# A change to a kernel

A Trainium2 kernel in Tile. Each change is traced through the code before it is run; then its result is given, and at the end why.

## The inputs

From the reference program:

~~~python
D_MODEL = 1024
BATCH = 1
SEQ = 1024
DEPTH = 1
HEAD_DIM = 64
NSA_HEADS = 8
NSA_KV_GROUPS = 2
NSA_WIDTH = NSA_HEADS * HEAD_DIM
CMP_STRIDE = 16
CMP_BLOCK = 2 * CMP_STRIDE
CMP_HIDDEN = 128
SLC_BLOCK = 64
SLC_TOPN = 16
NSA_WINDOW = 512
SLC_QUERY_BLOCK = 64
SWA_HEADS = 4
SWA_KV_HEADS = 2
SWA_WIDTH = SWA_HEADS * HEAD_DIM
SWA_WINDOW = 128
RWKV_HEADS = 4
RWKV_WIDTH = RWKV_HEADS * HEAD_DIM
DECAY_LORA = 64
ICLR_LORA = 64
VRES_LORA = 32
RWKV_SHIFT_WIDTH = 3 * RWKV_WIDTH + DECAY_LORA + ICLR_LORA
N_BRANCHES = 3
QUERY_BLOCK = 128
NORM_EPS = 1e-6
GN_EPS = 64e-5
NEG_INF = -1e30
FORCE = 1e9
F32 = jnp.float32
N_IN = sum(size for _, size in IN_SEGMENTS)
kernel_name = "hybrid_nsa_swa_rwkv7_gated_parallel"
_first_inputs = setup_inputs
_narrow_inputs = setup_inputs
~~~

The reference program's inputs, by name, type and shape:

~~~text
x: float32 [1, 1024, 1024]
norm_g: float32 [1, 1024]
w_in: float32 [1, 1024, 6808]
b_merge: float32 [1, 3, 1024]
cmp_pe_k: float32 [1, 32, 64]
cmp_w1_k: float32 [1, 2048, 128]
cmp_w2_k: float32 [1, 128, 64]
cmp_pe_v: float32 [1, 32, 64]
cmp_w1_v: float32 [1, 2048, 128]
cmp_w2_v: float32 [1, 128, 64]
swa_sinks: float32 [1, 4]
rwkv_mu: float32 [1, 896]
rwkv_w0: float32 [1, 256]
rwkv_w2: float32 [1, 64, 256]
rwkv_a0: float32 [1, 256]
rwkv_a2: float32 [1, 64, 256]
rwkv_k_k: float32 [1, 256]
rwkv_k_a: float32 [1, 256]
rwkv_r_k: float32 [1, 4, 64]
rwkv_ln_w: float32 [1, 256]
rwkv_ln_b: float32 [1, 256]
rwkv_v0: float32 [0, 256]
rwkv_v1: float32 [0, 256, 32]
rwkv_v2: float32 [0, 32, 256]
proj_a: float32 [1, 512, 1024]
proj_b: float32 [1, 256, 1024]
proj_c: float32 [1, 256, 1024]
w_out: float32 [1, 1024, 1024]
final_g: float32 [1024]
~~~

## The kernel

This version passes the check below. Parts that the changes do not touch are left out, as marked.

~~~python
import math
from contextlib import ExitStack
import concourse.bass as bass
import concourse.tile as tile
from concourse import mybir
from concourse._compat import with_exitstack
from concourse.masks import make_identity
F32 = mybir.dt.float32
F32R = mybir.dt.float32r
BF16 = mybir.dt.bfloat16
AF = mybir.ActivationFunctionType
OP = mybir.AluOpType
AX = mybir.AxisListType
PSUM = bass.MemoryType.PSUM
P = 128
T = 1024
D = 1024
KT = D // P
NH = 512
NB = T // P
CH = 64
NCH = T // CH
HB = CH // 2
G_LORA = (5200, 7440)
G_KK = (3870, 9360)
G_GM = (1390, 840)
G_BK = (600, 600)
G_UV = (190, 280)
G_INV = (15000, 16500)
G_P1 = (1680, 2800)
G_CH = (640, 1040)
G_GN = (2500, 3250)
G_V, G_CM = 5600, 2880
G_Q, G_SCORE, G_OWN, G_FIRST, G_LAST = (1510, 90, 1110), (500, 950, 950), 390, (780, 1390, 1330), (480, 1140, 700)
TB, LATE = 6, 4
CP = 1
WR, WB = 512, 2
G_0, WP, PSP = 0, 1, 0
START = "x:0 wa:0-2 x:1 wa:2-8 k0:0-2 x:2 k0:2-8 x:3 z6 x:4 x:5 x:6 x:7"
SE = 0
RQ = 512
ORDER = (0, 1, 2, 3, 4, 5, 6, 7)
PB, NMB, LAG = 6, 4, 6
NEG = -1e30
LINE = 64
NORM_EPS = 1e-6
GN_EPS = 64e-5
DEC = math.exp(-0.5)
OFF = dict(a_q=0, kv_cmp=512, kv_slc=768, kv_win=1024, gate=1280, a_z=1304, b_q=1816,
           b_kv=2072, b_z=2328, c_shift=2584, c_z=3480, merge=3736)
W_TILES, W_COLS = {}, []
def _tile(name, *ranges):
    W_TILES[name] = len(W_COLS)
    W_COLS.append(ranges)
_tile("wa", (OFF["c_shift"] + 768, 128))
for _p in range(2):
    for _i, _n in enumerate("rkv"):
# ... lines 58 to 76 left out
V_COLS = [(OFF["kv_slc"] + 128, 64), (OFF["kv_win"] + 128, 64),
          (OFF["kv_slc"] + 192, 64), (OFF["kv_win"] + 192, 64),
          (OFF["b_kv"] + 128, 128), (OFF["gate"], 24)]
NV = sum(n for _, n in V_COLS)
VSET = {("slc", 0): 0, ("win", 0): 1, ("slc", 1): 2, ("win", 1): 3, ("b", 0): 4, ("b", 1): 5}
VEC = dict(norm_g=0, b_merge=8, mu_wa=32, mu_r=33, mu_k=35, mu_v=37, w0=39, a0=41, k_k=43,
           k_a=45, r_k=47, ln_w=49, ln_b=51)
NVEC = 53
class Stream:
    def __init__(self):
        self.tasks = []
        self.open = False
        self.due = 0.0
    def add(self, *gens):
        self.tasks += gens
    def run(self, ns):
        self.due += ns
        while self.due > 0 and self.tasks:
            self.open = True
            try:
                self.due -= next(self.tasks[0])
            except StopIteration:
                self.tasks.pop(0)
                self.open = False
    def first(self, *gens):
        i = int(self.open)
        self.tasks[i:i] = gens
    def need(self, *gens):
        while any(g in self.tasks for g in gens):
            dense(self.tasks.pop(0))
            self.open = False
    def finish(self):
        if self.open:
            dense(self.tasks.pop(0))
            self.open = False
    def drain(self):
        self.run(1e12)
def dense(gen):
    for _ in gen:
        pass
def lined(pool, cols, **kw):
    n = LINE // 4
    return pool.tile([P, (cols + n - 1) // n * n], F32, **kw)[:, 0:cols]
@with_exitstack
def trunk(ctx, tc, a, out):
    nc = tc.nc
    pe, act, dve, pool = nc.tensor, nc.scalar, nc.vector, nc.gpsimd
    cst = ctx.enter_context(tc.tile_pool(name="cst", bufs=1))
    edge = ctx.enter_context(tc.tile_pool(name="edge", bufs=1, side="right"))
    rowok = edge.tile([P, 8], F32, name="rowok")[:, 0:1]
    xh_stack = ctx.enter_context(ExitStack())
    xhp = xh_stack.enter_context(tc.tile_pool(name="xh", bufs=1, side="right"))
    wst = ctx.enter_context(tc.tile_pool(name="wst", bufs=2))
    pj_stack = ctx.enter_context(ExitStack())
    gst = pj_stack.enter_context(tc.tile_pool(name="gst", bufs=2))
    pj = pj_stack.enter_context(tc.tile_pool(name="pj", bufs=2, space=PSUM))
    vec = lined(cst, NVEC, name="vec")
    nc.scalar.dma_start(vec, a["vec"])
    eps = lined(cst, 2, name="eps")
    dve.memset(eps[:, 0:1], NORM_EPS)
    dve.memset(eps[:, 1:2], GN_EPS)
    def col(name, i=0, t=vec):
        return t[:, VEC[name] + i:VEC[name] + i + 1]
    def split_w(src, n):
        hi, lo = wst.tile([P, n], F32R, name="wh"), wst.tile([P, n], F32R, name="wl")
        if not isinstance(src, list):
            src = [src[:, i:i + WR] for i in range(0, n, WR)]
        c1 = 0
        for piece in src:
            c = slice(c1, c1 + piece.shape[-1])
            c1 = c.stop
            load_w(wst.tile([P, WR], F32, name="wr", bufs=WB)[:, 0:piece.shape[-1]], piece, hi[:, c], lo[:, c])
        return hi, lo
    def load_w(raw, src, hi, lo):
        nc.sync.dma_start(raw, src)
        act.activation(hi, raw, AF.Copy)
        weng[0].tensor_sub(lo, raw, hi.bitcast(F32))
    weng = [dve]
    x_hi = xhp.tile([P, KT, T], F32R, name="x_hi")
    x_lo = xhp.tile([P, KT, T], F32R, name="x_lo")
    ident = cst.tile([P, P], F32, name="ident")
    make_identity(nc, ident)
    def mm3(ps, lhs, rhs, n):
        cost = max(107.0, ps.shape[-1] / 2.4)
        for k in range(n):
            lh, ll = lhs(k)
            rh, rl = rhs(k)
            pe.matmul(ps, lh, rh, start=k == 0, stop=False)
            yield cost
            pe.matmul(ps, lh, rl, start=False, stop=False)
            yield cost
            pe.matmul(ps, ll, rh, start=False, stop=k == n - 1)
            yield cost
    def weights(name):
        return [w.rearrange("p (k n) -> p k n", k=KT) for w in split_w(a["w"][W_TILES[name]], KT * P)]
    def product(hi, lo, ts, ps):
        return mm3(ps, lambda k: (hi[:, k], lo[:, k]), lambda k: (x_hi[:, k, ts], x_lo[:, k, ts]), KT)
    def project(name, evac, w=None):
        hi, lo = w or weights(name)
        for h in range(2):
            ts = slice(h * NH, (h + 1) * NH)
            ps = pj.tile([P, NH], F32, name="pj")
            yield from product(hi, lo, ts, ps)
            evac(h, ts, ps)
    y_scr = tc.dram_tile([2, P, T], F32, name="y_scr")
    o_scr = tc.dram_tile([3, 4, 64, T], F32, name="o_scr")
    z_scr = tc.dram_tile([8, P, T], F32, name="z_scr")
    g_scr = [[tc.dram_tile([2, P, T], F32, name=f"g_scr{b}{m}") for m in range(4)] for b in range(3)]
    def zgate(i):
        def evac(h, ts, ps):
            t = gst.tile([P, NH], F32, name="gs")
            act.activation(t, ps, AF.Tanh, scale=0.5)
            dve.scalar_tensor_tensor(t, t, 1.0, ps, op0=OP.add, op1=OP.mult)
            nc.sync.dma_start(z_scr[i, :, ts], t)
        return f"z{i}", evac
    def mgate(br, m):
        def evac(h, ts, ps):
            t = gst.tile([P, NH], F32, name="gs")
            act.activation(t, ps, AF.Tanh, bias=col("b_merge", 8 * br + m, hvec), scale=0.5)
            nc.sync.dma_start(g_scr[br][m // 2][m % 2, :, ts], t)
        return f"m{br}{m}", evac
    fill = Stream()
    hvec = lined(cst, NVEC, name="hvec")
    dve.tensor_scalar(hvec, vec, 0.5, None, op0=OP.mult)
    first = {}
    pj0_stack = ExitStack()
    pj0 = pj0_stack.enter_context(tc.tile_pool(name="pj0", bufs=1, space=PSUM))
    with tc.tile_pool(name="x0", bufs=1) as x0, tc.tile_pool(name="x0p", bufs=1, space=PSUM) as x0p:
        names, xrs = ("wa", "k0"), []
        ws = {n: [x0.tile([P, KT * P], F32R, name=f"w{i}{n}") for i in range(2)] for n in names}
        act.activation(lined(x0, 1, name="warm"), eps[:, 0:1], AF.Sqrt)
        for step in START.split():
            what, *c = step.split(":")
            if what == "x":
                xrs.append(x0.tile([P, D], F32, name="xr", bufs=6))
                nc.sync.dma_start(xrs[-1], a["x"][len(xrs) * P - P:len(xrs) * P])
            elif what in names:
                c0, c1 = [int(i) for i in c[0].split("-")]
                c = slice(c0 * P, c1 * P)
                load_w(x0.tile([P, (c1 - c0) * P], F32, name=f"raw{step}"), a["w"][W_TILES[what]][:, c], ws[what][0][:, c], ws[what][1][:, c])
            else:
                w6 = weights(what)
        for n in names:
            for h in range(2):
                first[n, h] = pj0.tile([P, NH], F32, name=f"p{n}{h}")
        def normalised(i):
            ts = slice(2 * i * P, 2 * i * P + 2 * P)
            for xr in xrs[2 * i:2 * i + 2]:
                ss = lined(x0, 2, name="ss", bufs=4)
                act.activation(x0.tile([P, D], F32, name="sq", bufs=2), xr, AF.Square, accum_out=ss[:, 0:1])
                act.activation(ss[:, 1:2], ss[:, 0:1], AF.Sqrt, bias=eps[:, 0:1], scale=1.0 / D)
                dve.reciprocal(ss[:, 1:2], ss[:, 1:2])
                dve.tensor_scalar(xr, xr, ss[:, 1:2], None, op0=OP.mult)
            for k2 in range(0, KT, 2):
                tr = x0p.tile([P, 2, 2, P], F32, name="tr", bufs=2)
                for j in range(2):
                    for b in range(2):
                        pe.transpose(tr[:, j, b], xrs[2 * i + b][:, (k2 + j) * P:(k2 + j + 1) * P], ident)
                for j in range(2):
                    k, t = k2 + j, tr[:, j].rearrange("p b t -> p (b t)")
                    act.activation(x_hi[:, k, ts], t, AF.Copy, scale=col("norm_g", k))
                    dve.scalar_tensor_tensor(x_lo[:, k, ts], t, col("norm_g", k), x_hi[:, k, ts].bitcast(F32),
                                             op0=OP.mult, op1=OP.subtract)
        def begun(i):
            h, o = divmod(i, 2)
            ts = slice(2 * i * P, 2 * i * P + 2 * P)
            for k in range(KT):
                for n in names:
                    ps = first[n, h][:, 2 * o * P:2 * o * P + 2 * P]
                    hi, lo = [w[:, k * P:(k + 1) * P] for w in ws[n]]
                    pe.matmul(ps, hi, x_hi[:, k, ts], start=k == 0, stop=False, skip_group_check=True)
                    pe.matmul(ps, lo, x_hi[:, k, ts], start=False, stop=False, skip_group_check=True)
                    pe.matmul(ps, hi, x_lo[:, k, ts], start=False, stop=k == KT - 1, skip_group_check=True)
        fill.add(project(*zgate(6), w6))
        normalised(0)
        for i in range(4):
# ... lines 253 to 255 left out
            if i == 1:
                fill.run(5000)
    identb = cst.tile([P, P], BF16, name="identb")
    pool.tensor_copy(identb, ident)
    blk1 = cst.tile([P, P], F32R, name="blk1")
    with tc.tile_pool(name="blk", bufs=1) as bp:
        blk0 = bp.tile([P, P], F32, name="blk0")
        pool.memset(blk0, 0.0)
        pool.memset(blk0[0:64, 0:64], 1.0)
        pool.memset(blk0[64:128, 64:128], 1.0)
        pool.tensor_copy(blk1, blk0)
    caus = cst.tile([P, P], BF16, name="caus")
    pool.memset(caus, 0.0)
    pool.affine_select(caus, caus, pattern=[[-1, P]], compare_op=OP.is_ge, fill=NEG, base=0,
                       channel_multiplier=1)
    cmpm = cst.tile([P, NB, 64], BF16, name="cmpm")
# ... lines 272 to 274 left out
    seen = cst.tile([P, P], F32, name="seen")
# ... lines 276 to 279 left out
    pool.affine_select(rowok, rowok, pattern=[[0, 1]], compare_op=OP.is_ge, fill=0.0, base=-31,
                       channel_multiplier=1)
    fill.add(*[project(*zgate(i)) for i in (7, 4, 5, 0, 1, 2, 3)])
    fill.add(*[project(*mgate(b, m)) for b in (2, 0, 1) for m in range(8)])
    rwkv(tc, a, first, pj0_stack, ident, blk1, vec, hvec, eps, col, project, fill, y_scr, z_scr)
    weng[0] = (dve, pool)[WP]
    attention(tc, a, gst, ident, identb, caus, seen, cmpm, rowok, project, mm3, x_hi, x_lo, fill, o_scr)
    fill.drain()
    weng[0] = dve
    pj_stack.close()
    xh_stack.close()
    finish(tc, a, out, eps, split_w, mm3, wst, y_scr, o_scr, z_scr, g_scr)
def rwkv(tc, a, first, pj0_stack, ident, blk1, vec, hvec, eps, col, project, fill, y_scr, z_scr):
    nc = tc.nc
    pe, act, dve, pool = nc.tensor, nc.scalar, nc.vector, nc.gpsimd
    with ExitStack() as st:
        big = st.enter_context(tc.tile_pool(name="rk", bufs=1))
        tmp = st.enter_context(tc.tile_pool(name="rkt", bufs=1))
        def t4(name):
            return tmp.tile([P, T], F32R if name in ("hi", "lo") else F32, name=name, tag="t4", bufs=9)
        def head_sums(ps, hi, lo):
            pe.matmul(ps, blk1, hi, start=True, stop=False)
            pe.matmul(ps, blk1, lo, start=False, stop=True)
        def lower(i, lo, x, hi):
            (dve, pool)[SE >> i & 1].tensor_sub(lo, x, hi.bitcast(F32))
        gmask = big.tile([P, 2, CH], F32, name="gmask")
        pool.memset(gmask, 1.0)
# ... lines 307 to 310 left out
        keep = big.tile([P, NCH, CH], BF16, name="keep")
        pool.memset(keep, 1.0)
        pool.memset(keep[:, :, 0:1], 0.0)
        wa2 = big.tile([P, 256], F32, name="wa2")
        nc.scalar.dma_start(wa2, a["wa2"])
        def shifted(name, mu, out_tile):
            z = lined(tmp, T + 1, name="z")
            pool.memset(z[:, 0:1], 0.0)
            def evac(h, ts, ps):
                act.activation(z[:, 1 + h * NH:1 + (h + 1) * NH], ps, AF.Copy)
            if (name, 0) in first:
                for h in range(2):
                    evac(h, slice(h * NH, (h + 1) * NH), first[name, h])
            else:
                fill.finish()
                dense(project(name, evac))
            d = t4("d")
            pool.tensor_sub(d, z[:, 0:T], z[:, 1:T + 1])
            dve.scalar_tensor_tensor(out_tile, d, mu, z[:, 1:T + 1], op0=OP.mult, op1=OP.add)
        wa = big.tile([P, T], F32, name="wa")
        shifted("wa", col("mu_wa"), wa)
        act.activation(wa[0:64], wa[0:64], AF.Tanh)
        xk0 = t4("xk")
        shifted("k0", col("mu_k", 0), xk0)
        pj0_stack.close()
        ps_g = st.enter_context(tc.tile_pool(name="rkg", bufs=4, space=PSUM))
        ps_c = st.enter_context(tc.tile_pool(name="rkc", bufs=1, space=PSUM))
        fill.run(G_0)
        for p in range(2):
            if p == 0:
                xk = xk0
            else:
                xk = t4("xk")
                shifted(f"k{p}", col("mu_k", p), xk)
            slw, ai = t4("lora"), t4("lora")
            psl = [[ps_g.tile([P, NH], F32, name="g") for h in range(2)] for j in range(2)]
            for h in range(2):
                for j in range(2):
                    rs = slice(64 * j, 64 * j + 64)
                    pe.matmul(psl[j][h], wa2[rs, p * P:(p + 1) * P], wa[rs, h * NH:(h + 1) * NH], start=True, stop=True)
            for j, (o, b) in enumerate(((slw, "w0"), (ai, "a0"))):
                for h in range(2):
                    act.activation(o[:, h * NH:(h + 1) * NH], psl[j][h], AF.Tanh, bias=col(b, p, hvec), scale=0.5)
            dve.tensor_scalar(slw, slw, 0.5 * DEC, 0.5 * DEC, op0=OP.mult, op1=OP.add)
            cl = t4("cl")
            dve.tensor_tensor_scan(cl, keep.rearrange("p c t -> p (c t)"), slw, 0.0, op0=OP.mult, op1=OP.add)
            dprev = slw
            pool.tensor_sub(dprev, cl, slw)
            act.activation(dprev, dprev, AF.Exp, scale=-1.0)
            dcum = t4("dcum")
            act.activation(dcum, cl, AF.Exp, scale=-1.0)
            act.activation(cl, cl, AF.Exp)
            dinv = cl
            fill.run(G_LORA[p])
            dve.tensor_scalar(ai, ai, 0.5, 0.5, op0=OP.mult, op1=OP.add)
            AR = big.tile([P, NCH, 2, CH], F32, name="AR")
            BK = big.tile([P, NCH, 2, CH], F32, name="BK")
            def c3(t):
                return t.rearrange("p (c t) -> p c t", t=CH)
            kk = t4("kk")
            dve.tensor_scalar(kk, xk, col("k_k", p), None, op0=OP.mult)
            sq = t4("sq")
            act.activation(sq, kk, AF.Square)
            sqh = t4("hi")
            for h in range(2):
                ts = slice(h * NH, (h + 1) * NH)
                act.activation(sqh[:, 0:NH], sq[:, ts], AF.Copy)
                lower(0, sqh[:, NH:], sq[:, ts], sqh[:, 0:NH])
                fill.run(G_KK[p] // 2)
                ps = ps_g.tile([P, NH], F32, name="g")
                head_sums(ps, sqh[:, 0:NH], sqh[:, NH:])
                act.activation(sq[:, ts], ps, AF.Sqrt)
            dve.tensor_scalar(sq, sq, 1e-12, None, op0=OP.max)
            for i in range(0, T, RQ):
                dve.reciprocal(sq[:, i:i + RQ], sq[:, i:i + RQ])
            dve.tensor_mul(kk, kk, sq)
            dve.tensor_mul(AR[:, :, 0], c3(kk), c3(dprev))
            dve.scalar_tensor_tensor(kk, kk, -1.0, ai, op0=OP.mult, op1=OP.mult)
            dve.tensor_mul(BK[:, :, 0], c3(kk), c3(dinv))
            dve.tensor_scalar(ai, ai, -1.0, col("k_a", p), op0=OP.add, op1=OP.mult)
            dve.scalar_tensor_tensor(xk, ai, 1.0, xk, op0=OP.add, op1=OP.mult)
            dve.tensor_mul(BK[:, :, 1], c3(xk), c3(dinv))
            dchunk = big.tile([P, NCH], F32, name="dchunk")
            dve.tensor_copy(dchunk, c3(dcum)[:, :, CH - 1])
            xr = t4("xr")
            shifted(f"r{p}", col("mu_r", p), xr)
            dve.tensor_mul(AR[:, :, 1], c3(xr), c3(dcum))
            dve.scalar_tensor_tensor(xr, xr, col("r_k", p), xk, op0=OP.mult, op1=OP.mult)
            xrl, xrh = t4("lo"), t4("hi")
            act.activation(xrh, xr, AF.Copy)
            lower(1, xrl, xr, xrh)
            xv = tmp.tile([P, CH + T], F32, name="xv")
            pool.memset(xv[:, 0:CH], 0.0)
            shifted(f"v{p}", col("mu_v", p), xv[:, CH:])
            GM = big.tile([P, NCH, 2, 2, CH], F32, name="GM")
            for c0 in range(0, NCH, 4):
                psm = [ps_g.tile([P, 4, P], F32, name="g") for _ in range(2)]
                for c in range(4):
                    for h in range(2):
                        hs = slice(64 * h, 64 * h + 64)
                        pe.matmul(psm[h][:, c], BK[hs, c0 + c].rearrange("p j t -> p (j t)"),
                                  AR[hs, c0 + c].rearrange("p j t -> p (j t)"), start=True, stop=True)
                for h in range(2):
                    dve.tensor_tensor(GM[:, c0:c0 + 4, h].rearrange("p c j t -> p c (j t)"), psm[h],
                                      gmask.rearrange("p j t -> p (j t)").unsqueeze(1).to_broadcast([P, 4, P]),
                                      op=OP.mult)
                fill.run(G_GM[p])
            scr = tc.dram_tile([2, NCH, 2, HB, HB], F32, name=f"scr{p}")
            scr2 = tc.dram_tile([2, 2, NCH, 2, HB, HB], F32, name=f"scr2{p}")
            for b in range(2):
                nc.sync.dma_start(scr[b].rearrange("c h s t -> s (c h) t"),
                                  GM[b * HB:(b + 1) * HB, :, :, 0, b * HB:(b + 1) * HB].rearrange(
                                      "s c h t -> s (c h) t"))
            bonus = t4("bonus")
            for h in range(2):
                ts = slice(h * NH, (h + 1) * NH)
                ps = ps_g.tile([P, NH], F32, name="g")
                head_sums(ps, xrh[:, ts], xrl[:, ts])
                dve.tensor_mul(bonus[:, ts], ps, xv[:, CH + h * NH:CH + (h + 1) * NH])
            UV = big.tile([P, NCH, 2, 64], F32, name="UV")
            for c0 in range(0, NCH, 4):
                ps = ps_g.tile([P, 4, P], F32, name="g")
                for c in range(4):
                    pe.transpose(ps[:, c], xv[:, (c0 + c) * CH:(c0 + c) * CH + P], ident)
                act.activation(UV[64:128, c0:c0 + 4].rearrange("p c h v -> p c (h v)"), ps[64:128], AF.Copy)
                fill.run(G_UV[p])
            At = big.tile([CH, NCH, 2, 64], F32, name="At")
            for c8 in range(0, NCH, 8):
                ps = ps_g.tile([P, 8, 64], F32, name="g")
# ... lines 440 to 445 left out
                for c0 in range(c8, c8 + 8, 4):
                    ps = ps_g.tile([P, 4, P], F32, name="g")
                    for c in range(4):
                        pe.transpose(ps[0:CH, c], AR[:, c0 + c, 0], ident)
                    act.activation(At[:, c0:c0 + 4].rearrange("p c h k -> p c (h k)"), ps[0:CH], AF.Copy)
                fill.run(2 * G_UV[p])
            BKt = big.tile([P, NCH, P], F32, name="BKt")
            for c0 in range(0, NCH, 4):
                bs = t4("bs")[:, 0:8 * CH].rearrange("p (c t) -> p c t", c=4)
                dve.tensor_mul(bs, BK[:, c0:c0 + 4].rearrange("p c j t -> p c (j t)"),
                               dchunk[:, c0:c0 + 4].unsqueeze(2).to_broadcast([P, 4, 2 * CH]))
                fill.run(G_BK[p])
                ps = ps_g.tile([P, 4, P], F32, name="g")
                for c in range(4):
                    pe.transpose(ps[:, c], bs[:, c], ident)
                act.activation(BKt[:, c0:c0 + 4], ps, AF.Copy)
            IV = big.tile([P, NCH, 2, CH], F32, name="IV", tag="BK")
            IV = IV.rearrange("p c j t -> p (c j t)")
            AI = IV[0:64, 0:HB * HB].rearrange("p (s t) -> p s t", t=HB)
            TI = IV[0:64, HB * HB:].rearrange("p (s t) -> p s t", t=HB)
# ... lines 466 to 479 left out
            TT = big.tile([CH, 2 * NCH, CH], F32, name="TT")
# ... lines 481 to 486 left out
            for q in range(2):
                ps = ps_g.tile([P, NCH, HB], F32, name="g")
# ... lines 489 to 492 left out
                ps = ps_g.tile([P, NCH, HB], F32, name="g")
# ... lines 494 to 498 left out
            TA = big.tile([CH, NCH, 2, 64], F32, name="TA", tag="BK")
            TAT = t4("TAT").rearrange("p (c t) -> p c t", t=CH)
            TB = t4("TB").rearrange("p (c t) -> p c t", t=CH)
            S = t4("S").rearrange("p (c v) -> p c v", v=64)
            pss = []
            for c8 in range(0, NCH, 8):
                psN = ps_c.tile([P, 8, 64], F32, name="psN", bufs=2)
                pss.append(psN)
                psT = ps_g.tile([P, 8, CH], F32, name="g")
# ... lines 508 to 511 left out
                for c0 in range(c8, c8 + 8, 4):
                    psA = ps_g.tile([P, 4, 2, 64], F32, name="g")
                    psU = ps_g.tile([P, 4, 2, 64], F32, name="g")
# ... lines 515 to 520 left out
                    act.activation(UV[0:64, c0:c0 + 4], psU[CH:P], AF.Copy)
                    fill.run(G_BK[p])
                psB = ps_g.tile([P, 8, 64], F32, name="g")
                for c in range(c8, c8 + 8):
# ... lines 525 to 528 left out
                for c in range(c8, c8 + 8):
                    for h in range(2):
                        hs = slice(64 * h, 64 * h + 64)
                        pe.matmul(psN[hs, c - c8], BKt[:, c, hs], UV[:, c, h], start=c == c8, stop=False,
                                  skip_group_check=True)
                fill.run(G_BK[p])
            pool.memset(S[:, 0], 0.0)
            Sb = big.tile([P, NCH, 2, 64], F32, name="Sb", tag="At")
            pool.memset(Sb[0:64, :, 1], 0.0)
            pool.memset(Sb[64:128, :, 0], 0.0)
            for c in range(NCH - 1):
                ps = pss[c // 8][:, c % 8]
                if c > 0:
                    for h in range(2):
                        hs = slice(64 * h, 64 * h + 64)
                        pe.matmul(ps[hs], TB[hs, c], S[hs, c], start=False, stop=True, skip_group_check=True)
                dve.scalar_tensor_tensor(S[:, c + 1], S[:, c], dchunk[:, c:c + 1], ps, op0=OP.mult, op1=OP.add)
                fill.run(G_CH[p])
            y = t4("y")
            z = t4("oz")
            nc.sync.dma_start(z, z_scr[6 + p])
            for c8 in range(0, NCH, 8):
                for h in range(2):
                    hs = slice(64 * h, 64 * h + 64)
                    act.activation(Sb[hs, c8:c8 + 8, h], S[hs, c8:c8 + 8], AF.Copy)
                ps = ps_g.tile([P, 4, P], F32, name="g")
# ... lines 555 to 558 left out
                for j in range(2):
                    u = UV[0:64, c8 + j:c8 + 8:2].rearrange("p c h v -> p c (h v)")
                    dve.tensor_add(u, u, ps[64 * j:64 * j + 64])
                fill.run(G_CH[p])
                psy = ps_g.tile([P, 8, CH], F32, name="g")
                for c in range(c8, c8 + 8):
                    for h in range(2):
                        hs = slice(64 * h, 64 * h + 64)
                        pe.matmul(psy[hs, c - c8], UV[:, c, h], GM[:, c, h, 1], start=True, stop=False)
                        pe.matmul(psy[hs, c - c8], Sb[:, c, h], AR[:, c, 1], start=False, stop=True)
                act.activation(y[:, c8 * CH:(c8 + 8) * CH], psy.rearrange("p c t -> p (c t)"), AF.Copy)
                fill.run(G_CH[p])
            for h in range(2):
                ts = slice(h * NH, (h + 1) * NH)
                ps = ps_g.tile([P, NH], F32, name="g")
                ys = t4("hi")
                act.activation(ys[:, NH:], y[:, ts], AF.Copy)
                lower(2, ys[:, 0:NH], y[:, ts], ys[:, NH:])
                head_sums(ps, ys[:, NH:], ys[:, 0:NH])
                dve.scalar_tensor_tensor(y[:, ts], ps, -1.0 / 64, y[:, ts], op0=OP.mult, op1=OP.add)
                ys, sq2 = t4("hi"), t4("sq")[:, 0:NH]
                act.activation(sq2, y[:, ts], AF.Square)
                act.activation(ys[:, NH:], sq2, AF.Copy)
                lower(3, ys[:, 0:NH], sq2, ys[:, NH:])
                fill.run(G_GN[p])
                ps = ps_g.tile([P, NH], F32, name="g")
                head_sums(ps, ys[:, NH:], ys[:, 0:NH])
                act.activation(sq2, ps, AF.Sqrt, bias=eps[:, 1:2], scale=1.0 / 64)
                for i in range(0, NH, min(NH, RQ)):
                    dve.reciprocal(sq2[:, i:i + RQ], sq2[:, i:i + RQ])
                dve.scalar_tensor_tensor(y[:, ts], y[:, ts], col("ln_w", p), sq2, op0=OP.mult, op1=OP.mult)
                dve.scalar_tensor_tensor(y[:, ts], y[:, ts], col("ln_b", p), bonus[:, ts], op0=OP.add, op1=OP.add)
                pool.tensor_mul(y[:, ts], y[:, ts], z[:, ts])
            nc.sync.dma_start(y_scr[p], y)
def attention(tc, a, gst, ident, identb, caus, seen, cmpm, rowok, project, mm3, x_hi, x_lo, fill, o_scr):
    nc = tc.nc
    pe, act, dve, pool = nc.tensor, nc.scalar, nc.vector, nc.gpsimd
    with ExitStack() as st:
        qk = st.enter_context(tc.tile_pool(name="qk", bufs=1))
        kv = st.enter_context(tc.tile_pool(name="kv", bufs=1))
        def queries(name):
            q = [qk.tile([P, T], F32R, name="q", bufs=4) for _ in range(2)]
            def evac(h, ts, ps):
                for i in range(2):
                    own, oth = slice(64 * i, 64 * i + 64), slice(64 - 64 * i, 128 - 64 * i)
                    act.activation(q[i][own, ts], ps[own], AF.Copy, scale=0.125)
                    dve.scalar_tensor_tensor(q[i][oth, ts], ps[own], 0.125, q[i][own, ts].bitcast(F32), op0=OP.mult,
                                             op1=OP.subtract)
            return q, project(name, evac)
        def keys(name):
            k = [[qk.tile([P, T], F32R, name="k", bufs=4) for _ in range(2)] for _ in range(2)]
            def evac(h, ts, ps):
                t = gst.tile([P, NH], F32, name="gs")
                act.activation(t, ps, AF.Copy)
                for i in range(2):
                    own, oth = slice(64 * i, 64 * i + 64), slice(64 - 64 * i, 128 - 64 * i)
                    act.activation(k[i][0][own, ts], t[own], AF.Copy)
                    act.activation(k[i][0][oth, ts], t[own], AF.Copy)
                    for o in (own, oth):
                        dve.tensor_sub(k[i][1][o, ts], t[own], k[i][0][own, ts].bitcast(F32))
            return k, project(name, evac)
        def qkeys(kname, *qnames):
            k, *gens = keys(kname)
            q = []
            for n in qnames:
                t, gen = queries(n)
                q += t
                gens.append(gen)
            fill.first(*gens)
            return k, q, gens
        V = kv.tile([P, NB, 6, 2, 64], F32R, name="V")
        gate = kv.tile([P, NB, 24], F32, name="gate")
        with tc.tile_pool(name="wv", bufs=1, side="right") as wvp, \
                tc.tile_pool(name="pjv", bufs=2, space=PSUM) as pjv:
            raw = wvp.tile([P, KT, NV], F32, name="raw")
            hi, lo = [wvp.tile([P, KT, (NV + 15) // 16 * 16], F32R, name=n)[:, :, 0:NV] for n in ("hi", "lo")]
            for k2 in range(0, KT, 2):
                ks = slice(k2, k2 + 2)
                nc.sync.dma_start(raw[:, ks], a["wv"][:, ks])
                act.activation(hi[:, ks], raw[:, ks], AF.Copy)
                dve.tensor_sub(lo[:, ks], raw[:, ks], hi[:, ks].bitcast(F32))
            kb, qb, gens = qkeys("kb", "qb0", "qb1")
            fill.run(G_V)
            for b in range(NB):
                bs = slice(b * P, (b + 1) * P)
                ps = pjv.tile([P, NH], F32, name="pjv")
                dense(mm3(ps[:, 0:NV], lambda k: (x_hi[:, k, bs], x_lo[:, k, bs]), lambda k: (hi[:, k], lo[:, k]), KT))
                pv = ps[:, 0:384].rearrange("p (s d) -> p s d", d=64)
                act.activation(V[:, b, :, 0], pv, AF.Copy)
# ... lines 648 to 650 left out
        ps_s = st.enter_context(tc.tile_pool(name="ps_s", bufs=3, space=PSUM))
        ps_o = st.enter_context(tc.tile_pool(name="ps_o", bufs=1, space=PSUM))
        kcc = kv.tile([P, 2, 2, 64], F32R, name="kcc")
        vcc = kv.tile([P, 2, 2, 64], F32R, name="vcc")
        with tc.tile_pool(name="cm", bufs=1, side="right") as cm:
            x2s = []
            for name, i in (("kc", 0), ("vc", 1)):
                x2 = cm.tile([P, 2, T + 32], F32, name="x2", bufs=2)
# ... lines 659 to 661 left out
                pec = cm.tile([P, 16], F32, name="pec", bufs=2)
                nc.sync.dma_start(pec, a["pe"][i])
                dve.tensor_copy(x2[:, 0, T:T + 32:2], pec)
                def evac(h, ts, ps):
                    for g in range(2):
                        hs = slice(64 * g, 64 * g + 64)
                        dve.tensor_copy(x2[0:64, g, ts], ps[hs])
                        u = slice(max(1, h * NH), (h + 1) * NH)
                        act.activation(x2[64:128, g, u.start - 1:u.stop - 1], x2[0:64, g, u], AF.Copy)
# ... lines 671 to 673 left out
            for i in range(2):
                w1 = cm.tile([P, 16, P], F32, name="w1", bufs=2)
                nc.sync.dma_start(w1, a["w1"][i])
                w2 = cm.tile([P, 64], F32, name="w2", bufs=2)
                nc.sync.dma_start(w2, a["w2"][i])
                ph = ps_o.tile([P, 2, 65], F32, name="tr", bufs=2)
# ... lines 680 to 684 left out
                th = cm.tile([P, 2, 64], F32, name="cth")
                act.activation(th, ph[:, :, 0:64], AF.Tanh, bias=bias[:, 1:2], scale=0.5)
                hb = cm.tile([P, 2, 64], F32, name="hb")
# ... lines 688 to 690 left out
                po = ps_o.tile([P, 2, 64], F32, name="pv")
                if i == 0:
                    w2d = cm.tile([P, 2, 64], F32, name="w2d")
# ... lines 694 to 699 left out
                else:
                    hd = cm.tile([P, 2, 2, 64], F32, name="hd")
# ... lines 702 to 709 left out
        wk = st.enter_context(tc.tile_pool(name="wk", bufs=2))
        def mask(ps, m):
            pe.matmul(ps, identb, m, start=False, stop=True, skip_group_check=True)
        def emit(pv, i, qs):
            o = wk.tile([P, 4, P], F32, name="o")
            dve.tensor_copy(o, pv)
            ol = wk.tile([64, 4, P], F32, name="ol")
            act.activation(ol, o[64:128], AF.Copy)
            dve.tensor_add(ol, ol, o[0:64])
            nc.sync.dma_start(o_scr[i, :, :, qs].rearrange("h d q -> d h q"), ol)
        late = []
        def flush(n):
            while len(late) > n:
                late.pop(0)()
        def products(pv, v, th, tl, start=False, stop=False):
            pe.matmul(pv, v.rearrange("p j d -> p (j d)"), th, start=start, stop=False, skip_group_check=True)
            pe.matmul(pv, v.rearrange("p j d -> p (j d)"), tl, start=False, stop=stop, skip_group_check=True)
        def transposes(p4, both, prods):
            tr = ps_o.tile([P, 4, P], F32, name="tr", bufs=2)
            for h in range(4):
                pe.transpose(tr[:, h], p4[h], ident)
            th = wk.tile([P, 4, P], F32R, name="th", bufs=TB)
            act.activation(th, tr, AF.Copy)
            tl = wk.tile([P, 4, P], F32R, name="tl", bufs=TB)
# ... lines 734 to 738 left out
            for t, name in ((th, "th"), (tl, "tl")):
                f = wk.tile([P, 4, P], F32R, name=name, bufs=TB)
# ... lines 741 to 748 left out
        def swa_unit(b, kb, qb):
# ... lines 750 to 753 left out
            nm = wk.tile([P, 4, 4], F32, name="nm", bufs=NMB)
            p4 = wk.tile([P, 4, P], F32, name="p", bufs=PB)
            def score(u):
                us = slice(2 * u, 2 * u + 2)
                ps = ps_s.tile([P, 2, nk, P], F32, name="s")
# ... lines 759 to 780 left out
            def block():
                def prods(*parts):
                    pv = ps_o.tile([P, 4, P], F32, name="pv")
                    for j in range(nk):
                        th, tl = parts[2 * j:2 * j + 2]
                        for g in range(2):
                            gs = slice(2 * g, 2 * g + 2)
                            products(pv[:, gs], V[:, b - j, 4 + g], th[:, gs], tl[:, gs], start=j == 0 and g == 0,
                                     stop=j == nk - 1)
                    emit(pv, 2, qs)
                transposes([p4[:, h] for h in range(4)], nk == 2, prods)
# ... lines 792 to 794 left out
        def cmp_unit(g, b, q, pv):
            un = Unit()
            qs = slice(b * P, (b + 1) * P)
            nm = wk.tile([P, 4, 4], F32, name="nm", bufs=NMB)
            p4 = wk.tile([P, 4, 64], F32, name="p", bufs=PB)
            def score():
                ps = ps_s.tile([P, 4, 2, 64], F32, name="s")
# ... lines 802 to 814 left out
            def block():
                tr = ps_o.tile([P, 2, P], F32, name="tr", bufs=2)
                for i in range(2):
                    pe.transpose(tr[:, i], p4[:, 2 * i:2 * i + 2].rearrange("p j n -> p (j n)"), ident)
                t = wk.tile([P, 2, 2, P], F32R, name="th", bufs=TB)
# ... lines 820 to 823 left out
                def prods():
                    pe.matmul(pv[0], vcc[:, g].rearrange("p j d -> p (j d)"), t.rearrange("p i j q -> p (i j) q"),
                              start=False, stop=True, skip_group_check=True)
                    emit(pv[0], g, qs)
# ... lines 828 to 831 left out
        def nsa_unit(g, b, br, ks, q, pv):
# ... lines 833 to 839 left out
            nm = wk.tile([P, 2, 4, 4], F32, name="nm", bufs=NMB)
            ps_of = {}
            own = []
            def weights(h, c):
                t, i = ps_of[h, c]
                return t[:, i]
            def score_own():
                ps = ps_s.tile([P, 4, P], F32, name="s")
                for h in range(4):
                    for j in range(2):
                        pe.matmul(ps[:, h], q[h][:, qs], ks[j][:, qs], start=h == 0 and j == 0, stop=h == 3 and j == 1,
                                  skip_group_check=True)
                own.append(wk.tile([P, 4, P], F32, name="p", bufs=PB))
                act.activation(own[0], ps, AF.Copy)
            def score(c, h0, nh):
                n = min(NH, w - c * NH)
                hs = slice(h0, h0 + nh)
                if h0 % 2 == 0:
                    p = wk.tile([P, max(nh, 2), n], F32, name="p", bufs=PB)
                    for i in range(max(nh, 2)):
                        ps_of[h0 + i, c] = p, i
                ps = ps_s.tile([P, nh, n], F32, name="s")
# ... lines 862 to 875 left out
                if c == nchunk - 1 and h0 + nh == 4:
                    scale()
            def scale():
                gt = gate[:, b, 8 * br + 4 * g:8 * br + 4 * g + 4]
                if nchunk == 2:
# ... lines 881 to 898 left out
            def block(kb_):
                both = wrap and kb_ == 0
                def prods(th, tl, *far):
                    if br == 1 and kb_ == 0:
                        pv.append(ps_o.tile([P, 4, P], F32, name="pv"))
                    s = VSET["slc" if br == 1 else "win", g]
                    products(pv[0], V[:, b if both else k0 + kb_, s], th, tl, start=br == 1 and kb_ == 0)
                    if both:
                        products(pv[0], V[:, k0, s], *far)
                c, o = divmod(kb_ * P, NH)
                transposes([weights(h, c)[:, o:o + P] for h in range(4)], both, prods)
# ... lines 910 to 953 left out
def finish(tc, a, out, eps, split_w, mm3, wst, y_scr, o_scr, z_scr, g_scr):
    nc = tc.nc
    pe, act, dve, pool = nc.tensor, nc.scalar, nc.vector, nc.gpsimd
    KB = ((0, 4), (4, 2), (6, 2))
    GF, GL = (6, 7), {(2, 0): (4,), (2, 2): (5,), (2, 4): (0,), (2, 6): (1,), (1, 0): (2,), (1, 2): (3,)}
    HB_, GB, YB, TT_, OB = 5, 4, 14, 3, 1
    WO = {(1, 2): (4,), (1, 6): (5,), (0, 0): (6, 7), (0, 2): (0, 1), (0, 4): (2, 3)}
    with ExitStack() as st:
        wo = st.enter_context(tc.tile_pool(name="wo", bufs=1, side="right"))
        mxp = st.enter_context(tc.tile_pool(name="mx", bufs=1, side="right"))
        mixed = mxp.tile([P, KT, T], F32, name="mixed")
        fgp = st.enter_context(tc.tile_pool(name="fgp", bufs=1))
        fg = fgp.tile([P, D], F32, name="fg")
        po = st.enter_context(tc.tile_pool(name="op", bufs=4, space=PSUM))
        hp = st.enter_context(tc.tile_pool(name="hp", bufs=2))
        wk = yp = st.enter_context(tc.tile_pool(name="yy", bufs=YB))
        def parts(names, shape, first):
            return [(hp if first else yp).tile(shape, F32R, name=n, tag="ya" if first else "yy") for n in names]
        with tc.tile_pool(name="pp", bufs=4, space=PSUM) as pp:
            def gated(i):
                y_hi, y_lo = parts(("y_hi", "y_lo"), [P, T], i == GF[0])
                y = hp.tile([P, T], F32, name="y", tag="h", bufs=HB_)
# ... lines 976 to 978 left out
                else:
                    z = hp.tile([P, T], F32, name="z", tag="h", bufs=HB_)
# ... lines 981 to 992 left out
            for br in (2, 1, 0):
                i0, n = KB[br]
                for m2 in range(0, 8, 2):
# ... lines 996 to 998 left out
                    gs = [wk.tile([P, 2, NH], F32, name="g", tag="g", bufs=GB) for _ in range(2)]
# ... lines 1000 to 1003 left out
                    for k in WO.get((br, m2), ()):
                        if k < 4:
                            o_hi[k], o_lo[k] = parts(("o_hi", "o_lo"), [P, D], k == 0)
                        else:
                            o_hi[k], o_lo[k] = [wo.tile([P, D], F32R, name=n, tag=f"wo{k}", bufs=2) for n in ("o_hi", "o_lo")]
                        raw = hp.tile([P, D], F32, name="wor", tag="wor", bufs=OB)
# ... lines 1010 to 1015 left out
                    for m, h in (0, 0), (1, 0), (0, 1), (1, 1):
                        ts = slice(h * NH, (h + 1) * NH)
                        ps = pp.tile([P, NH], F32, name="pp")
# ... lines 1019 to 1023 left out
                        else:
                            t = wk.tile([P, NH], F32, name="t", tag="t", bufs=TT_)
# ... lines 1026 to 1029 left out
        for b in range(NB):
            bs = slice(b * P, (b + 1) * P)
            x = hp.tile([P, D], F32, name="x", tag="h", bufs=HB_)
            nc.sync.dma_start(x, a["x"][bs])
            sq = wk.tile([P, D], F32, name="sq", tag="g", bufs=GB)
            ss = wk.tile([P, 4], F32, name="ss", bufs=2)
            mh, ml = [yp.tile([P, KT, P], F32R, name=n, tag="yy") for n in ("mh", "ml")]
# ... lines 1037 to 1041 left out
            for i, (n0, n1) in enumerate(zip(cuts, cuts[1:])):
                ns = slice(n0, n1)
                ps = po.tile([P, NH], F32, name="op")[:, 0:n1 - n0]
# ... lines 1045 to 1059 left out
    tiles = np.stack([np.concatenate([w[:, c:c + n] for c, n in r], axis=1) for r in W_COLS])
# ... lines 1061 to 1067 left out
    mu = i["rwkv_mu"][0]
# ... lines 1069 to 1082 left out
def kernel(**inputs):
# ... lines 1084 to 1088 left out
    aps = {k: nc.dram_tensor(k, v.shape, mybir.dt.from_np(v.dtype), kind="ExternalInput").ap()
           for k, v in arrays.items()}
    out = nc.dram_tensor("out", (T, D), F32, kind="ExternalOutput").ap()
# ... lines 1092 to 1096 left out
~~~

## The check

Each version is built for the chip and then run in the instruction-level simulator with its race detector on. The run must end, and the outputs must be finite and agree with the reference within bounds. A version can fail by a data race, a semaphore race, a deadlock, NaN or inf, wrong values, a read of memory that it has not written, or a refusal by the build. The simulator fills memory that was never written with NaN and refuses most reads of bytes that still belong to an earlier tile. Tile gives a tile its slot at its first write; tiles of one tag take their slots in the order in which the code first writes them, while other ready work may be reordered; a deadlock over slots is found when the kernel is built.

## Change 1, to the kernel above

~~~diff
--- before.py
+++ after.py
@@ -21,8 +21,8 @@
 CH = 64
 NCH = T // CH
 HB = CH // 2
-G_LORA = (5200, 7440)
-G_KK = (3870, 9360)
+G_LORA = (2400, 2400)
+G_KK = (1500, 6000)
 G_GM = (1390, 840)
 G_BK = (600, 600)
 G_UV = (190, 280)
@@ -30,7 +30,7 @@
 G_P1 = (1680, 2800)
 G_CH = (640, 1040)
 G_GN = (2500, 3250)
-G_V, G_CM = 5600, 2880
+G_V, G_CM = 13000, 2880
 G_Q, G_SCORE, G_OWN, G_FIRST, G_LAST = (1510, 90, 1110), (500, 950, 950), 390, (780, 1390, 1330), (480, 1140, 700)
 TB, LATE = 6, 4
 CP = 1
@@ -198,6 +198,8 @@
     fill = Stream()
     hvec = lined(cst, NVEC, name="hvec")
     dve.tensor_scalar(hvec, vec, 0.5, None, op0=OP.mult)
+    ovec = lined(cst, NVEC, name="ovec")
+    dve.tensor_scalar(ovec, vec, -1.0, 1.0, op0=OP.mult, op1=OP.add)
     first = {}
     pj0_stack = ExitStack()
     pj0 = pj0_stack.enter_context(tc.tile_pool(name="pj0", bufs=1, space=PSUM))
@@ -281,7 +283,7 @@
                        channel_multiplier=1)
     fill.add(*[project(*zgate(i)) for i in (7, 4, 5, 0, 1, 2, 3)])
     fill.add(*[project(*mgate(b, m)) for b in (2, 0, 1) for m in range(8)])
-    rwkv(tc, a, first, pj0_stack, ident, blk1, vec, hvec, eps, col, project, fill, y_scr, z_scr)
+    rwkv(tc, a, first, pj0_stack, ident, blk1, vec, hvec, ovec, eps, col, project, fill, y_scr, z_scr)
     weng[0] = (dve, pool)[WP]
     attention(tc, a, gst, ident, identb, caus, seen, cmpm, rowok, project, mm3, x_hi, x_lo, fill, o_scr)
     fill.drain()
@@ -289,7 +291,7 @@
     pj_stack.close()
     xh_stack.close()
     finish(tc, a, out, eps, split_w, mm3, wst, y_scr, o_scr, z_scr, g_scr)
-def rwkv(tc, a, first, pj0_stack, ident, blk1, vec, hvec, eps, col, project, fill, y_scr, z_scr):
+def rwkv(tc, a, first, pj0_stack, ident, blk1, vec, hvec, ovec, eps, col, project, fill, y_scr, z_scr):
     nc = tc.nc
     pe, act, dve, pool = nc.tensor, nc.scalar, nc.vector, nc.gpsimd
     with ExitStack() as st:
@@ -317,31 +319,35 @@
             z = lined(tmp, T + 1, name="z")
             pool.memset(z[:, 0:1], 0.0)
             def evac(h, ts, ps):
-                act.activation(z[:, 1 + h * NH:1 + (h + 1) * NH], ps, AF.Copy)
+                act.activation(z[:, 1 + h * NH:1 + (h + 1) * NH], ps, AF.Copy, scale=col(*mu))
+                dve.scalar_tensor_tensor(out_tile[:, ts], ps, col(*mu, ovec), z[:, ts], op0=OP.mult, op1=OP.add)
             if (name, 0) in first:
                 for h in range(2):
                     evac(h, slice(h * NH, (h + 1) * NH), first[name, h])
             else:
                 fill.finish()
                 dense(project(name, evac))
-            d = t4("d")
-            pool.tensor_sub(d, z[:, 0:T], z[:, 1:T + 1])
-            dve.scalar_tensor_tensor(out_tile, d, mu, z[:, 1:T + 1], op0=OP.mult, op1=OP.add)
         wa = big.tile([P, T], F32, name="wa")
-        shifted("wa", col("mu_wa"), wa)
+        shifted("wa", ("mu_wa", 0), wa)
         act.activation(wa[0:64], wa[0:64], AF.Tanh)
         xk0 = t4("xk")
-        shifted("k0", col("mu_k", 0), xk0)
+        shifted("k0", ("mu_k", 0), xk0)
         pj0_stack.close()
         ps_g = st.enter_context(tc.tile_pool(name="rkg", bufs=4, space=PSUM))
         ps_c = st.enter_context(tc.tile_pool(name="rkc", bufs=1, space=PSUM))
+        def keys(p, xk):
+            kk, sq = t4("kk"), t4("sq")
+            hl = [t4("hi") for _ in range(2)]
+            for h in range(2):
+                ts = slice(h * NH, (h + 1) * NH)
+                dve.tensor_scalar(kk[:, ts], xk[:, ts], col("k_k", p), None, op0=OP.mult)
+                act.activation(sq[:, ts], kk[:, ts], AF.Square)
+                act.activation(hl[h][:, 0:NH], sq[:, ts], AF.Copy)
+                lower(0, hl[h][:, NH:], sq[:, ts], hl[h][:, 0:NH])
+            return xk, kk, sq, hl
         fill.run(G_0)
+        xk, kk, sq, hl = keys(0, xk0)
         for p in range(2):
-            if p == 0:
-                xk = xk0
-            else:
-                xk = t4("xk")
-                shifted(f"k{p}", col("mu_k", p), xk)
             slw, ai = t4("lora"), t4("lora")
             psl = [[ps_g.tile([P, NH], F32, name="g") for h in range(2)] for j in range(2)]
             for h in range(2):
@@ -351,49 +357,39 @@
             for j, (o, b) in enumerate(((slw, "w0"), (ai, "a0"))):
                 for h in range(2):
                     act.activation(o[:, h * NH:(h + 1) * NH], psl[j][h], AF.Tanh, bias=col(b, p, hvec), scale=0.5)
+            for h in range(2):
+                ts = slice(h * NH, (h + 1) * NH)
+                fill.run(G_LORA[p] // 2)
+                ps = ps_g.tile([P, NH], F32, name="g")
+                head_sums(ps, hl[h][:, 0:NH], hl[h][:, NH:])
+                act.activation(sq[:, ts], ps, AF.Sqrt)
             dve.tensor_scalar(slw, slw, 0.5 * DEC, 0.5 * DEC, op0=OP.mult, op1=OP.add)
             cl = t4("cl")
             dve.tensor_tensor_scan(cl, keep.rearrange("p c t -> p (c t)"), slw, 0.0, op0=OP.mult, op1=OP.add)
-            dprev = slw
-            pool.tensor_sub(dprev, cl, slw)
-            act.activation(dprev, dprev, AF.Exp, scale=-1.0)
             dcum = t4("dcum")
             act.activation(dcum, cl, AF.Exp, scale=-1.0)
             act.activation(cl, cl, AF.Exp)
             dinv = cl
-            fill.run(G_LORA[p])
-            dve.tensor_scalar(ai, ai, 0.5, 0.5, op0=OP.mult, op1=OP.add)
             AR = big.tile([P, NCH, 2, CH], F32, name="AR")
             BK = big.tile([P, NCH, 2, CH], F32, name="BK")
             def c3(t):
                 return t.rearrange("p (c t) -> p c t", t=CH)
-            kk = t4("kk")
-            dve.tensor_scalar(kk, xk, col("k_k", p), None, op0=OP.mult)
-            sq = t4("sq")
-            act.activation(sq, kk, AF.Square)
-            sqh = t4("hi")
-            for h in range(2):
-                ts = slice(h * NH, (h + 1) * NH)
-                act.activation(sqh[:, 0:NH], sq[:, ts], AF.Copy)
-                lower(0, sqh[:, NH:], sq[:, ts], sqh[:, 0:NH])
-                fill.run(G_KK[p] // 2)
-                ps = ps_g.tile([P, NH], F32, name="g")
-                head_sums(ps, sqh[:, 0:NH], sqh[:, NH:])
-                act.activation(sq[:, ts], ps, AF.Sqrt)
             dve.tensor_scalar(sq, sq, 1e-12, None, op0=OP.max)
             for i in range(0, T, RQ):
                 dve.reciprocal(sq[:, i:i + RQ], sq[:, i:i + RQ])
+            fill.run(G_KK[p])
             dve.tensor_mul(kk, kk, sq)
-            dve.tensor_mul(AR[:, :, 0], c3(kk), c3(dprev))
-            dve.scalar_tensor_tensor(kk, kk, -1.0, ai, op0=OP.mult, op1=OP.mult)
-            dve.tensor_mul(BK[:, :, 0], c3(kk), c3(dinv))
-            dve.tensor_scalar(ai, ai, -1.0, col("k_a", p), op0=OP.add, op1=OP.mult)
+            dve.tensor_mul(AR[:, :, 0, 1:], c3(kk)[:, :, 1:], c3(dcum)[:, :, 0:CH - 1])
+            dve.tensor_copy(AR[:, :, 0, 0], c3(kk)[:, :, 0])
+            dve.scalar_tensor_tensor(kk, ai, 1.0, kk, op0=OP.add, op1=OP.mult)
+            dve.scalar_tensor_tensor(BK[:, :, 0], c3(kk), -0.5, c3(dinv), op0=OP.mult, op1=OP.mult)
+            dve.tensor_scalar(ai, ai, -1.0, col("k_a", p, hvec), op0=OP.add, op1=OP.mult)
             dve.scalar_tensor_tensor(xk, ai, 1.0, xk, op0=OP.add, op1=OP.mult)
             dve.tensor_mul(BK[:, :, 1], c3(xk), c3(dinv))
             dchunk = big.tile([P, NCH], F32, name="dchunk")
             dve.tensor_copy(dchunk, c3(dcum)[:, :, CH - 1])
             xr = t4("xr")
-            shifted(f"r{p}", col("mu_r", p), xr)
+            shifted(f"r{p}", ("mu_r", p), xr)
             dve.tensor_mul(AR[:, :, 1], c3(xr), c3(dcum))
             dve.scalar_tensor_tensor(xr, xr, col("r_k", p), xk, op0=OP.mult, op1=OP.mult)
             xrl, xrh = t4("lo"), t4("hi")
@@ -401,7 +397,7 @@
             lower(1, xrl, xr, xrh)
             xv = tmp.tile([P, CH + T], F32, name="xv")
             pool.memset(xv[:, 0:CH], 0.0)
-            shifted(f"v{p}", col("mu_v", p), xv[:, CH:])
+            shifted(f"v{p}", ("mu_v", p), xv[:, CH:])
             GM = big.tile([P, NCH, 2, 2, CH], F32, name="GM")
             for c0 in range(0, NCH, 4):
                 psm = [ps_g.tile([P, 4, P], F32, name="g") for _ in range(2)]
@@ -568,6 +564,10 @@
                         pe.matmul(psy[hs, c - c8], Sb[:, c, h], AR[:, c, 1], start=False, stop=True)
                 act.activation(y[:, c8 * CH:(c8 + 8) * CH], psy.rearrange("p c t -> p (c t)"), AF.Copy)
                 fill.run(G_CH[p])
+            if p == 0:
+                xk = t4("xk")
+                shifted("k1", ("mu_k", 1), xk)
+                later = keys(1, xk)
             for h in range(2):
                 ts = slice(h * NH, (h + 1) * NH)
                 ps = ps_g.tile([P, NH], F32, name="g")
@@ -590,6 +590,8 @@
                 dve.scalar_tensor_tensor(y[:, ts], y[:, ts], col("ln_b", p), bonus[:, ts], op0=OP.add, op1=OP.add)
                 pool.tensor_mul(y[:, ts], y[:, ts], z[:, ts])
             nc.sync.dma_start(y_scr[p], y)
+            if p == 0:
+                xk, kk, sq, hl = later
 def attention(tc, a, gst, ident, identb, caus, seen, cmpm, rowok, project, mm3, x_hi, x_lo, fill, o_scr):
     nc = tc.nc
     pe, act, dve, pool = nc.tensor, nc.scalar, nc.vector, nc.gpsimd
~~~

### Trace

1. Hunks, in order.
 - `G_LORA`, `G_KK`, `G_V`: filler budgets only.
 - `ovec`: a new [P, 53] tile in `cst`, holding 1 - vec.
 - `rwkv` call and signature: `ovec` passed on.
 - `shifted`: the z evacuation scaled by mu, a DVE write of `out_tile` straight from PSUM, the t4 tile `d` removed, `mu` now a (name, index) pair.
 - New `keys(p, xk)`: t4 tiles `kk`, `sq`, two `hi`, called before the loop.
 - Loop head: the k1 projection removed; head sums moved after the lora tanh; `dprev` and the 0.5 rescale of `ai` removed; AR, BK and xk formulas changed.
 - r and v calls take the new pair form.
 - After the y loop with p == 0: new `xk`, `shifted("k1")`, `later = keys(1, xk)`.
 - After the y store: `later` is unpacked for the next trip.

2. Budgets and order through DRAM. `nc.sync.dma_start(z, z_scr[6 + p])` needs the writes of z6 and z7 to be traced earlier. One `project` is 2 x 24 matmuls of 213 ns, about 10240 ns. For p=0, `fill.run(5000)` runs in the start phase, then 2400 + 1500 + 4 x 1390 = 9460, so z6 is complete by the GM loop. z7 is next in the stream, and 15 trips of `fill.run(G_CH[p])` at 640 plus all of p=1 come before the second read. This closes on `fill.add(*[project(*zgate(i)) for i in (7, ...`.

3. `ovec`. `dve.tensor_scalar(ovec, vec, -1.0, 1.0, op0=OP.mult, op1=OP.add)` writes all 53 columns after the load of `vec`; `col(*mu, ovec)` resolves to `col(name, i, ovec)`. The column exists and is written first. Growth is 64 x 4 = 256 bytes per partition, while the `d` name adds no slot of its own.

4. `shifted` values. Is the shift by one kept? The ACT write puts mu*x[t] at z[1+t]. For h=0 it covers columns 1..512; the DVE reads `z[:, ts]`, columns 0..511, with column 0 zeroed by `pool.memset(z[:, 0:1], 0.0)`. For h=1 ACT writes 513..1024 and the DVE reads 512..1023, column 512 coming from h=0. The result is (1-mu)x[t] + mu x[t-1], equal to the old mu(x[t-1]-x[t]) + x[t]. The DVE takes one tensor from PSUM and one from SBUF, within the Trainium skill's PSUM page rule of at most one PSUM tensor input. ACT and DVE both read the bank; Tile's same-bank tracking of two engines orders them. Closed.

5. Algebra of the loop head. `keep` is 0 at column 0 of each chunk, so the scan gives cl = slw there and the old dprev was exp(0) = 1: `dve.tensor_copy(AR[:, :, 0, 0], c3(kk)[:, :, 0])` agrees. For t > 0, cl - slw is cl[t-1], so dprev[t] is dcum[t-1]; the slices 1: and 0:CH-1 both have 63 columns. With `ai` left as the tanh, (ai+1)*kk*(-0.5)*dinv equals -kk*sigmoid*dinv, and (ai-1)*0.5*k_a equals the old (sigmoid-1)*k_a, since `hvec` halves the column. Values agree.

6. PSUM `g`, 4 slots. `psl` takes all four; the head sums then take a fifth tile. Does it block? Each `psl[j][h]` has its last read in the tanh line, which depends on no later `g` tile. A slot comes free. Closed.

7. The t4 tag: `tag="t4", bufs=9`. First trip: xk0, kk, sq, hi, hi make 5; slw and ai make 7. The head sums finish both hi tiles, leaving 5; cl makes 6. After the scan slw is finished; dcum keeps it at 6. Then kk, sq, ai, cl and xk finish by the xr line. `bonus` stays. TAT, TB, S and bonus are 4 printed tiles. These fit.

8. The new block at p=0, after the y loop. Live t4 tiles: `bonus` (last read in `dve.scalar_tensor_tensor(y[:, ts], ..., bonus[:, ts]`), `y`, and `oz` (last read in `pool.tensor_mul(y[:, ts], y[:, ts], z[:, ts])`). S, TAT and TB can be finished. Now `xk = t4("xk")` makes 4, and `keys(1, xk)` adds kk, sq, hi, hi: 8. Do any of these five end before the next trip? xk is read at p=1 in the BK formulas, kk in `dve.tensor_mul(kk, kk, sq)`, sq is rewritten by the Sqrt, and both hl tiles are read by `head_sums(ps, hl[h][:, 0:NH], hl[h][:, NH:])` at p=1. All five pass over the group-norm loop.

9. Group norm, h=0, with 8 slots held. `ys = t4("hi")`: first write takes slot 9, and its reads end at `head_sums(ps, ys[:, NH:], ys[:, 0:NH])`. That slot returns. Next `ys, sq2 = t4("hi"), t4("sq")[:, 0:NH]`. The first write is `act.activation(sq2, y[:, ts], AF.Square)`, so sq2 takes the ninth slot. Then `act.activation(ys[:, NH:], sq2, AF.Copy)` is the first write of the second ys and needs a tenth. The [:, 0:NH] slice does not shrink the tile: it still occupies one slot of the shared tag.

10. Can any of the nine be released first? sq2 is still needed by `act.activation(sq2, ps, AF.Sqrt, ...)`, where ps is the product of that ys. y, bonus and oz are read after that Sqrt, in the same h trip and again for h=1. That leaves the five carried tiles, released only in p=1.

11. Could reordering pull the p=1 head sums forward and free the hl tiles? Their ps is a `g` tile, and so are `psl` ahead of it. First writes within a tag follow code order, so they come after the group-norm `ps` whose first write is `head_sums(ps, ys[:, NH:], ys[:, 0:NH])`. That matmul needs the ys waiting for a slot. The circle is ys slot -> release of hl -> p=1 head sums -> `g` order -> group-norm head sums -> ys. xk, kk and sq end even later. No left-out line adds a slot: the printed `t4` fixes 9.

12. Did the old code meet this? It made xk, kk and sq for p=1 after the group norm, so there bonus, y, oz, ys and sq2 were 5 tiles. The count of 10 is new.

13. Forecast: values, PSUM use and the DRAM order hold up. The slots do not: ten t4 tiles must be live at the second `ys` of the p=0 group norm against nine slots, on every schedule. The build should find a deadlock over slots before any simulation.

Verdict before the run: it deadlocks (chance of passing: 4 in 100).

### Result

The version deadlocked.

~~~text
DeadlockException: Deadlock detected!
Tile z_2254 (needed by I-2255, InstMemset from kernel.py::320) is waiting for a slot of tag 'z' (without tag= or offset=, a tile's tag is its name) of pool 'rkt' (bufs=1); all of that tag's slots are held by z_2137.
Tile hi_1966 (needed by I-1969, InstActivation from kernel.py::581) is waiting for a slot of tag 't4' of pool 'rkt' (bufs=9); all of that tag's slots are held by bonus_969, hi_1949, hi_1950, kk_1947, oz_1728, sq_1948, sq_1967, xk_1836, y_1727.
Tile pj_2266 (needed by I-2267, InstMatmult from kernel.py::164) is waiting for a slot of tag 'pj' (without tag= or offset=, a tile's tag is its name) of pool 'pj' (bufs=2); all of that tag's slots are held by pj_2192, pj_2219.
Tile wr_2713 (needed by I-2714, InstDMACopy from kernel.py::151) is waiting for a slot of tag 'wr' (without tag= or offset=, a tile's tag is its name) of pool 'wst' (bufs=2); all of that tag's slots are held by wr_2647, wr_2651.
Tile wh_2645 (needed by I-2649, InstActivation from kernel.py::152) is waiting for a slot of tag 'wh' (without tag= or offset=, a tile's tag is its name) of pool 'wst' (bufs=2); all of that tag's slots are held by wh_2256, wh_2333.
If the tiles on a line above must be live at the same time, raise bufs= for their tag or give some of them another tag.
  line 1094, in kernel: with tile.TileContext(nc) as tc:
~~~

## Trying a fix

Steps 8 to 10 found this: `hi_1966` is the second group-norm `ys`, and the nine holders are `bonus`, `y`, `oz`, `sq_1967` and the five carried tiles. `sq_1948` is carried needlessly: after `lower`, the next trip's Sqrt overwrites it. Its squares should end in `keys`.

~~~diff
--- before.py
+++ after.py
@@ -345,7 +345,7 @@
                 act.activation(hl[h][:, 0:NH], sq[:, ts], AF.Copy)
                 lower(0, hl[h][:, NH:], sq[:, ts], hl[h][:, 0:NH])
-            return xk, kk, sq, hl
+            return xk, kk, hl
         fill.run(G_0)
-        xk, kk, sq, hl = keys(0, xk0)
+        xk, kk, hl = keys(0, xk0)
         for p in range(2):
             slw, ai = t4("lora"), t4("lora")
@@ -358,4 +358,5 @@
                 for h in range(2):
                     act.activation(o[:, h * NH:(h + 1) * NH], psl[j][h], AF.Tanh, bias=col(b, p, hvec), scale=0.5)
+            sq = t4("sq")
             for h in range(2):
                 ts = slice(h * NH, (h + 1) * NH)
@@ -592,5 +593,5 @@
             nc.sync.dma_start(y_scr[p], y)
             if p == 0:
-                xk, kk, sq, hl = later
+                xk, kk, hl = later
 def attention(tc, a, gst, ident, identb, caus, seen, cmpm, rowok, project, mm3, x_hi, x_lo, fill, o_scr):
     nc = tc.nc
~~~

Across the group norm seven tiles stay: `bonus`, `y`, `oz`, `xk`, `kk` and two `hi`. `ys` and `sq2` make nine, exactly `bufs=9`. In p=1 `slw` and `ai` also reach nine at most; the new `sq` then waits only for the end of p=0 tiles, none of which needs later work. No space is added and the values are unchanged. The risk is the zero margin, or a later fault that the build has not yet reached. Chance of passing: 87 in 100.

The patched version passed the check.

The run confirms that nine slots suffice once the squares end in `keys`, with values, space and races accepted by the check; the patched version was not run on a chip. The patch cures the fault and keeps the change. One sentence of the try is wrong: the new `sq` need not wait for a p=0 tile. Its first write, the Sqrt for h=0, follows `head_sums(ps, hl[h][:, 0:NH], hl[h][:, NH:])`, the last read of `hl[0]`, so by then that tile's slot can be free. It is `slw` and `ai` that wait for slots of the p=0 group norm while the seven tiles and its two temporaries fill all nine. `sq2` could instead take its own tag, space permitting, but no run tested that.

## Why change 1 failed

Tiles of one tag share `bufs` slots at whole size, each taken at its first write and held to its last use. When every holder depends on a later first write of that tag, or of another tag ordered behind it, no schedule exists. This is Tile's slot order as stated with the check. Before the change the `xk`, `kk` and `sq` for p=1 were first written after the p=0 group norm, so its two temporaries always found slots.

On a chip. The build stops while the instructions are being ordered, so no program exists and nothing reaches a chip.

The trace in hindsight. Steps 8 to 11 decided it, and they hold. Step 2 overstates one point: the second read of `z_scr` stands before the y loop and group norm of p=1, so only part of p=1 comes before it; its conclusion does not depend on this. Step 8 noted that `sq` is rewritten by the Sqrt, which is the opening for the repair: a tile whose contents are dead need not be carried. Step 7's "These fit" and step 8's "S, TAT and TB can be finished" rested partly on left-out lines; the failing build supports them, since none of TAT, TB or S is among the holders. The values that steps 4 and 5 call closed were not tested by that build, but the patched version leaves those formulas unchanged, and it passed.

To carry over. When work for the next loop trip is moved ahead of a block that draws on the same slot tag, count every tile whose last reader lies in that next trip plus the block's own live tiles, in first-write order, against `bufs`. A carried tile that is only overwritten there can be dropped and made anew.
